# A change to a kernel

A Trainium2 kernel in raw Bass. Each change is traced through the code before it is run; then its result is given, and at the end why.

## The inputs

From the reference program:

~~~python
D_MODEL = 1024
BATCH = 1
SEQ = 256
DEPTH = 2
N_MEM = 256
D_FF = 2816
EPS = 1e-6
GLA_HEADS = 4
GLA_DK = D_MODEL // 2 // GLA_HEADS
GLA_DV = D_MODEL // GLA_HEADS
GLA_GATE_RANK = 16
GLA_GATE_TAU = 16.0
GLA_CHUNK = 64
MLA_HEADS = 8
MLA_Q_RANK = 384
MLA_KV_RANK = 256
MLA_NOPE = 128
MLA_ROPE = 64
MLA_DV = 128
ROPE_BASE = 10000.0
Q_BLOCK = 128
MEM_HEADS = 4
MEM_DH = 128
MEM_Q_WIDTH = MEM_HEADS * MEM_DH
MIX_WIDTH = D_MODEL + MEM_Q_WIDTH
GLA_WIDTHS = (GLA_HEADS * GLA_DK, GLA_HEADS * GLA_DK, GLA_HEADS * GLA_DV,
              GLA_GATE_RANK, GLA_HEADS * GLA_DV, MEM_Q_WIDTH)
GLA_IN = sum(GLA_WIDTHS)
GLA_SPLITS = tuple(int(c) for c in np.cumsum(GLA_WIDTHS)[:-1])
MLA_WIDTHS = (MLA_Q_RANK, MLA_KV_RANK, MLA_ROPE, MEM_Q_WIDTH)
MLA_IN = sum(MLA_WIDTHS)
MLA_SPLITS = tuple(int(c) for c in np.cumsum(MLA_WIDTHS)[:-1])
N_GLA = (DEPTH + 1) // 2
N_MLA = DEPTH // 2
RET_HEADS = 4
RET_QK_DIM = 128
RET_V_DIM = 256
MLSTM_HEADS = 4
MLSTM_QK_DIM = 128
def setup_inputs(seed=0):
    out = dict(first_inputs(seed))
    for name, value in second_inputs(seed + 1).items():
        if name != "x":
            out[name + "_2"] = value
    return out
def setup_inputs(seed=0):
    import zlib
    import numpy as np
    out = dict(_drawn_inputs(seed))
    spreads = {}
    factors = {'ffn1_norm': 3.849,
     'ffn2_norm': 5.106,
     'mix_norm': 2.693,
     'mem_norm': 8.0,
     'memq_norm': 8.0,
     'memk_norm': 8.0,
     'gla_b_alpha': 2.801,
     'gla_out_norm': 5.767,
     'mla_q_norm': 8.0,
     'mla_kv_norm': 8.0,
     'mla_qn_norm': 8.0,
     'mla_qr_norm': 8.0,
     'mla_kn_norm': 8.0,
     'mla_kr_norm': 8.0,
     'b_merge_2': 8.0,
     'conv_b_2': 8.0,
     'ret_norm_g_2': 26.29,
     'mlstm_norm_g_2': 190.991}
    for name, (base, spread) in spreads.items():
        noise = np.random.default_rng([zlib.crc32(name.encode()), seed]).standard_normal(out[name].shape)
        drawn = base * np.exp(spread * noise) if base else spread * noise
        out[name] = __import__('jax').numpy.asarray(drawn.astype(out[name].dtype))
    for name, factor in factors.items():
        out[name] = (out[name] * factor).astype(out[name].dtype)
    return out
~~~

## The kernel

This version passes the check below. Parts that the changes do not touch are left out, as marked.

~~~python
from contextlib import ExitStack
import numpy as np
import concourse.bass as bass
from concourse import mybir
F32 = mybir.dt.float32
F32R = mybir.dt.float32r
BF16 = mybir.dt.bfloat16
U32 = mybir.dt.uint32
ACT = mybir.ActivationFunctionType
ALU = mybir.AluOpType
AX_X = mybir.AxisListType.X
P = 128
# ... lines 13 to 65 left out
for _group in ((("ones", 128), ("ident", 128)),
               (("ones_half", 128), ("rope_swap", 128), ("chunk_scan", 1024), ("gla_mask", 256), ("causal", 384), ("cos_m", 256),
# ... lines 68 to 77 left out
def steps(*names):
    at = {name: i + 1 for i, name in enumerate(names)}
    return lambda name, n=0: n * len(names) + at[name]
def build(nc, d_slots, d_x, d_mem, d_params, d_params2, d_consts, d_lngb, d_out):
    with ExitStack() as ctx:
# ... lines 83 to 91 left out
        in_hi = sb("in_hi", [P, 12, T], F32R)
        in_lo = sb("in_lo", [P, 12, T], F32R)
# ... lines 94 to 98 left out
        ws = sb("ws", [P, 9 * 2048])
# ... lines 100 to 104 left out
        ps = ctx.enter_context(nc.psum_tensor("ps", [P, 8, 512], F32))
        def const(name):
            o, w = CONSTS[name]
            return consts[:, o:o + w]
# ... lines 109 to 131 left out
        def bcast(ap, n):
            return ap.unsqueeze(1).to_broadcast([ap.shape[0], n, ap.shape[1]])
        def flat(v):
            return v.rearrange("p a b -> p (a b)")
        ones, ones_half, ident = const("ones"), const("ones_half"), const("ident")
# ... lines 137 to 141 left out
        consts_set = sem("consts_set")
        evicted = sem("evicted")
# ... lines 144 to 157 left out
        rms_sq, rms_act, rms_pe, rms_dve = sem("rms_sq"), sem("rms_act"), sem("rms_pe"), sem("rms_dve")
        split_hi, split_lo = sem("split_hi"), sem("split_lo")
        gla_act, gla_dve, gla_pe, gla_turn = sem("gla_act"), sem("gla_dve"), sem("gla_pe"), sem("gla_turn")
        gla_stats, gla_ms, gla_log, gla_rstd = sem("gla_stats"), sem("gla_ms"), sem("gla_log"), sem("gla_rstd")
        att_act, att_dve, att_pe = ([sem(f"att_{e}{n}") for n in range(7)] for e in ("act", "dve", "pe"))
        att_masked, mla_sq = sem("att_masked"), sem("mla_sq")
        tok_sums, tok_log, tok_factor, tok_turned, tok_kept = (
            sem("tok_sums"), sem("tok_log"), sem("tok_factor"), sem("tok_turned"), sem("tok_kept"))
        mla_act, mla_dve, mla_pe, mla_turn = sem("mla_act"), sem("mla_dve"), sem("mla_pe"), sem("mla_turn")
# ... lines 167 to 185 left out
        def act_hi(act, c, r=0):
            j = c % RING
            act.wait_ge(raw_full[j], 16 * (c // RING + 1) + 16 * r)
            if c >= RING or not isinstance(r, int):
                act.wait_ge(slot_used, c - 2 + 3 * r)
            act.activation(whi[:, j], raw[:, j], ACT.Copy).then_inc(hi_ready, 1)
# ... lines 192 to 200 left out
        def pe_narrow(pe, j, k, at):
            w = whi[:, j, k * 256:k * 256 + P]
            pe.matmul(ps[:, 7, 0:T], w, in_hi[:, at], start=(k == 0), stop=False, skip_group_check=True)
            return pe.matmul(ps[:, 7, 0:T], w, in_lo[:, at], start=False, stop=(k == DT - 1), skip_group_check=True)
# ... lines 205 to 228 left out
        def pe_pair(pe, out, j, at=range(DT)):
            for m in range(2):
                for k in range(DT):
                    last = pe_weight(pe, out[:, m * T:(m + 1) * T], j, k * 256 + m * P, in_hi[:, at[k]], in_lo[:, at[k]],
                                     k == 0, k == DT - 1)
            return last
        def pe_pair_first(pe, out, j, at, ready):
            for k in range(DT):
                ready(k)
                for m in range(2):
                    last = pe_weight(pe, out[:, m * T:(m + 1) * T], j, k * 256 + m * P, in_hi[:, at[k]], in_lo[:, at[k]],
                                     k == 0 and m == 0, False)
            return last
        def pe_pairs_first(pe, outs, js, ready_hi, ready_lo):
            blocks = [(out[:, m * T:(m + 1) * T], j, m * P) for out, j in zip(outs, js) for m in range(2)]
            for k in range(DT):
# ... lines 245 to 251 left out
                for b, (out, j, o) in enumerate(blocks):
                    w = slice(k * 256 + o, k * 256 + o + P)
                    last = pe.matmul(out, whi[:, j, w], in_lo[:, k], start=False, stop=False, skip_group_check=True)
                    if k == DT - 1 and b % 2:
                        last.then_inc(slot_used, 1)
        def pe_wide_half(pe, out, j, g, t, at):
            a = slice(t * P, (t + 1) * P)
            for kk in range(4):
# ... lines 260 to 262 left out
                last = pe.matmul(out, in_lo[:, at[k], a], whi[:, j, w], start=False, stop=(k == DT - 1))
            return last
        def pe_wide(pe, outs, j, g, free=None, at=range(DT)):
            for t in range(2):
                if g == 0:
                    pe.wait_ge(evicted, free + t)
# ... lines 269 to 286 left out
        def dve_split(dve, n, src, hi, lo):
            dve.wait_ge(split_hi, n + 1)
            dve.tensor_tensor(lo, src, hi.bitcast(F32), ALU.subtract).then_inc(split_lo, 1)
        RA = steps("log", "factor")
        def act_rms_square(act, src, squares):
            act.activation(squares, src, ACT.Square).then_inc(rms_sq, 1)
        def act_rms_factor(act, n, sums, factor, dim, exact=False):
            act.wait_ge(rms_pe, n + 1)
            act.activation(factor, sums, ACT.Ln, scale=1.0 / dim, bias=eps[:, 0:1]).then_inc(rms_act, 1)
# ... lines 296 to 298 left out
            act.activation(factor, factor, ACT.Exp, scale=-0.5).then_inc(rms_act, 1)
# ... lines 300 to 310 left out
        def pool_squares(pool, n, ready, src, sq, step, done):
            first = n * (SQUARE_STEPS - 1)
            for i in range(4):
# ... lines 314 to 317 left out
                if i:
                    pool.wait_ge(step, first + 2 * i)
                    pool.tensor_tensor(sq[:, 0:2], sq[:, 0:2], v, ALU.add).then_inc(done if i == 3 else step, 1)
# ... lines 321 to 330 left out
        last_hi, last_lo = in_hi[:, 8:10], in_lo[:, 8:10]
# ... lines 332 to 415 left out
        def dve_tok_lo(dve, m, t):
            for h in range(2):
# ... lines 418 to 420 left out
                dve.tensor_tensor(in_lo[:, k, a], src, in_hi[:, k, a].bitcast(F32), ALU.subtract).then_inc(tok_lo, 1)
        def pe_tok_half(pe, out, w_hi, w_lo, t, pause=None, then=None):
            a, o = slice(t * P, (t + 1) * P), out[:, t * 256:(t + 1) * 256]
            for g in range(2):
# ... lines 425 to 430 left out
                for k in range(4 * g, 4 * g + 4):
                    w = slice(k * 256, k * 256 + 256)
                    last = pe.matmul(o, in_lo[:, k, a], w_hi[:, w], start=False, stop=(k == DT - 1), skip_group_check=True)
            return last
        def pe_first_pair(pe, outs, m, c, half):
            for t in range(2):
                a, o = slice(t * P, (t + 1) * P), outs[t]
                for g in range(2):
# ... lines 439 to 449 left out
                    for kk in range(4):
                        k, w = 4 * g + kk, slice(kk * 512, kk * 512 + 512)
                        last = pe.matmul(o, in_lo[:, k, a], w_hi[:, w], start=False, stop=(k == DT - 1), skip_group_check=True)
# ... lines 453 to 542 left out
        def dve_ffn_in(dve, f, gain, k):
            dve.wait_ge(fin_hi, DT * f + k + 1)
            dve.scalar_tensor_tensor(in_lo[:, k], x[:, k], par(gain, k), in_hi[:, k].bitcast(F32), ALU.mult, ALU.subtract)\
# ... lines 546 to 548 left out
        def act_first_squares(act):
            for i in range(4):
                act.activation(sq_ffn[:, 2 * i:2 * i + 2], x[:, 2 * i:2 * i + 2], ACT.Square).then_inc(first_sq, 1)
        def dve_first_sum(dve):
            dve.wait_ge(first_sq, 1)
            for i in range(1, 4):
# ... lines 555 to 557 left out
                dve.tensor_tensor(sq_ffn[:, 0:2], sq_ffn[:, 0:2], sq_ffn[:, 2 * i:2 * i + 2], ALU.add)\
# ... lines 559 to 675 left out
            if f in (3, 4):
                dve_first_lo(dve, FFN_END[f], 0)
            elif f < 3:
                dve_lo(dve, c + FFN_SLOTS, r3)
                dve_lo(dve, c + FFN_SLOTS + 1, r3)
        def dve_add(dve, i, slots, scale, then=None):
            for k in range(DT):
                if k == 6:
                    dve.wait_ge(slot_used, slots)
                elif k % 2 == 0:
                    dve.wait_ge(acc_bank, 3 * i + k // 2 + 1)
                dve.scalar_tensor_tensor(x[:, k], acc[:, k], scale, x[:, k], ALU.mult, ALU.add).then_inc(x_done, 1)
                if then is not None and k:
# ... lines 689 to 695 stand in the diff
        att_small = sb("att_small", [P, 7, 4, 8])
        def att_rows(n):
            return [att_small[:, n, i, 0:2 * ATT_HEADS[n]].rearrange("p (t h) -> p t h", t=2) for i in range(4)]
        def att_keys(n, t):
            return P if n in ATT_MLA and t == 0 else 2 * P
        def att_view(n, v):
            return v[:, 0:ATT_HEADS[n] * (384 if n in ATT_MLA else 512)].rearrange("p (h k) -> p h k", h=ATT_HEADS[n])
        def att_ps(n, b):
            return ps[:, b:b + ATT_HEADS[n], 0:384 if n in ATT_MLA else 512]
        def att_tile(n, v, t):
            return v[:, :, 0:256] if t else v[:, :, 256:256 + att_keys(n, 0)]
        def pe_scores(pe, n, b, products):
            for h in range(ATT_HEADS[n]):
                for t in range(2):
                    pairs = products(h, t)
                    for i, (q, k) in enumerate(pairs):
                        last = pe.matmul(att_tile(n, att_ps(n, b), t)[:, h], q, k[:, 0:att_keys(n, t)], start=(i == 0),
                                         stop=(i == len(pairs) - 1), skip_group_check=True)
# ... lines 714 to 722 stand in the diff
            last.then_inc(att_pe[n], 1)
        def pe_attend(pe, n, b, probs_t, value):
            out, src = banks(b, ATT_HEADS[n] // 2, ATT_HEADS[n], T), att_view(n, probs_t)
            pe.wait_ge(att_act[n], AA("copied"))
            for h in range(ATT_HEADS[n]):
                pe.matmul(out[:, h], value(h, 0), src[:, h, 0:T], start=True, stop=False, skip_group_check=True)
                o = out[:, h, P:T] if n in ATT_MLA else out[:, h]
                last = pe.matmul(o, value(h, 1), src[:, h, T:], start=False, stop=True, skip_group_check=True)
            last.then_inc(att_pe[n], 1)
        def dve_att_max(dve, n, b, probs):
            row_max, neg_max, _, _ = att_rows(n)
            src = att_ps(n, b)
            dve.wait_ge(att_pe[n], AP_("scores"))
            if n in ATT_MLA:
                dve.tensor_tensor(att_view(n, probs), src, bcast(const("causal"), ATT_HEADS[n]), ALU.add).then_inc(att_masked, 1)
                src = att_view(n, probs)
                dve.wait_ge(att_masked, ATT_MLA.index(n) + 1)
            for t in range(2):
                last = dve.tensor_reduce(row_max[:, t], att_tile(n, src, t), AX_X, ALU.max)
            last.then_inc(att_dve[n], 1)
            dve.wait_ge(att_dve[n], AD("max"))
            dve.tensor_scalar(neg_max, row_max, -ATT_SCALE[n], None, ALU.mult).then_inc(att_dve[n], 1)
        def act_att_exp(act, n, b, probs):
            _, neg_max, row_sum, _ = att_rows(n)
            out = att_view(n, probs)
            src = out if n in ATT_MLA else att_ps(n, b)
            act.wait_ge(att_dve[n], AD("neg"))
            for h in range(ATT_HEADS[n]):
                for t in range(2):
                    last = act.activation(att_tile(n, out, t)[:, h], att_tile(n, src, t)[:, h], ACT.Exp, scale=ATT_SCALE[n],
                                          bias=neg_max[:, t, h:h + 1], accum_out=row_sum[:, t, h:h + 1])
            last.then_inc(att_act[n], 1)
        def dve_att_scale(dve, n, probs):
            _, _, row_sum, row_rec = att_rows(n)
            dve.wait_ge(att_act[n], AA("exp"))
            dve.reciprocal(row_rec, row_sum).then_inc(att_dve[n], 1)
# ... lines 759 to 766 stand in the diff
        def act_att_parts(act, n, b, k0, at, m):
            act.wait_ge(att_pe[n], AP_("out"))
            act_split(act, banks(b, ATT_HEADS[n] // 2, ATT_HEADS[n], T)[:, k0:k0 + m], in_hi[:, at:at + m])
        def dve_att_parts(dve, n, sp, b, k0, at, m):
            dve_split(dve, sp, banks(b, ATT_HEADS[n] // 2, ATT_HEADS[n], T)[:, k0:k0 + m], in_hi[:, at:at + m], in_lo[:, at:at + m])
        def pe_out_part(pe, c, i, at, kk, ms):
            j = (c + i) % RING
            if kk == 0:
                pe.wait_ge(lo_ready, c + i + 1)
            a_hi, a_lo = in_hi[:, at[2 * i + kk]], in_lo[:, at[2 * i + kk]]
            for m in ms:
                last = pe_weight(pe, acc[:, m], j, kk * D + m * P, a_hi, a_lo, i == 0 and kk == 0 and m % 2 == 0, False)
            return last
        def pe_out_last(pe, c, at):
            i = WOUT_SLOTS - 1
            pe.wait_ge(lo_ready, c + i + 1)
            pe_acc_last(pe, (c + i) % RING, lambda kk: in_hi[:, at[2 * i + kk]], lambda kk: in_lo[:, at[2 * i + kk]])
        def pe_out(pe, c, i, at):
            pe.wait_ge(lo_ready, c + i + 1)
            pe_acc_slot(pe, (c + i) % RING, lambda kk: in_hi[:, at[2 * i + kk]], lambda kk: in_lo[:, at[2 * i + kk]])\
# ... lines 787 to 793 left out
        def dve_head_norm(dve, n, src, gain, factor):
            dve.wait_ge(rms_act, RA("factor", n))
            dve.scalar_tensor_tensor(src, src, par(gain), factor, ALU.mult, ALU.mult).then_inc(rms_dve, 1)
        mem, mem_y, mem_sq = view(6144, DT, T), view(8192, DT, T), view(14336, DT, T)
        mem_hi, mem_lo = in_hi[:, 0:DT], in_lo[:, 0:DT]
# ... lines 799 to 830 left out
        def pe_mem(pe, c, n, e):
            pe.wait_ge(mem_lo_ready, n + 1)
            for s in range(4):
                pe.wait_ge(lo_ready, c + s + 1)
                if s < 2:
                    if e + s >= 3:
                        pe.wait_ge(evicted, e + s - 2)
# ... lines 838 to 842 left out
        def act_mem(act, c, n, e):
            def evict(s):
# ... lines 845 to 849 left out
                if s < 2:
                    act.activation(flat(mem_k[:, 2 * s:2 * s + 2]), src, ACT.Copy).then_inc(evicted, 1)
                else:
                    act.activation(mem_v[:, s - 2], src, ACT.Copy).then_inc(evicted, 1)
            act_log_exp(act)
            for i in range(4):
                act.wait_ge(x_done, DT * 3 * n + 2 * i + 2)
                act.activation(sq_main[:, 2 * i:2 * i + 2], x[:, 2 * i:2 * i + 2], ACT.Square).then_inc(mix_sq, 1)
# ... lines 858 to 861 left out
            act.wait_ge(rms_dve, RMS_MIX[n] + 1)
# ... lines 863 to 871 left out
            act.wait_ge(evicted, e + 4)
            act_rms_square(act, flat(mem_k), memk_sq)
            act_log(act)
        def pool_mix_squares(pool, n):
            pool.wait_ge(mix_sq, 4 * n + 1)
            for i in range(1, 4):
# ... lines 878 to 880 left out
                pool.tensor_tensor(sq_main[:, 0:2], sq_main[:, 0:2], sq_main[:, 2 * i:2 * i + 2], ALU.add)\
                    .then_inc(mix_step if i < 3 else rms_sq, 1)
        def dve_mem(dve, c, n):
            dve_lo(dve, c + 2)
            dve_lo(dve, c + 3)
            dve.wait_ge(rms_act, RA("factor", RMS_MIX[n]))
            for k in range(DT):
                last = dve.scalar_tensor_tensor(y_main[:, k], x[:, k], par(f"mix_norm{n}", k), stat[:, :], ALU.mult, ALU.mult)
            last.then_inc(rms_dve, 1)
            dve_split(dve, SPLIT_MIX[n], y_main[:, 0:4], in_hi[:, 8:12], in_lo[:, 8:12])
# ... lines 891 to 895 left out
            dve_split(dve, SPLIT_MIX[n] + 1, y_main[:, 4:6], in_hi[:, 0:2], in_lo[:, 0:2])
            dve_split(dve, SPLIT_MIX[n] + 2, y_main[:, 6:8], in_hi[:, 2:4], in_lo[:, 2:4])
        def pe_mix_tile(pe, n, k):
            if k in (0, 4, 6):
                pe.wait_ge(split_lo, SPLIT_MIX[n] + {0: 1, 4: 2, 6: 3}[k])
        RMS_MIX, RMS_MEMK, RMS_MEMQ, RMS_KV, RMS_CQ = (0, 3), (1, 4), (2, 5), 6, 7
        RMS_CHUNK = 8
        SPLIT_MIX, SPLIT_MEMO = (0, 8), (6, 13)
        SPLIT_GLA, SPLIT_LAT = 3, 11
        SPLIT_B2, SPLITS2 = 19, 10
        E_MEM, E_IN, E_B2 = (0, 18), (4, 22), 27
        W_MEM, W_GLA, W_B2, W_LAYER2 = (0, 5), 1, 6, 8
        assert E_IN[0] + 14 == E_MEM[1] and E_IN[1] + MLA_IN_SLOTS == E_B2
        GA = steps("low", "abs", "exp", "log", "en", "e", "e_last", "e_b", "decay")
        GD = steps("z", "min", "scan", "d_ref", "qe", "ke", "d_last", "k1", "qi", "k2", "k3a", "k3b",
                   "k2b", "masked", "scores", "gated0", "gated1")
        GP = steps("z", "scores", "out")
# ... lines 913 to 929 left out
        w_alpha = const("w_alpha")
        def chunks(v):
            return v.rearrange("p (g c) -> p g c", c=GLA_C)
        def last_of(v, i):
            return chunks(v)[:, :, i:i + 1].to_broadcast([P, 16, GLA_C])
# ... lines 935 to 941 left out
        def pe_gla(pe):
            c = L0_IN
            def run(a, b):
                for s in range(a, b):
                    pe.wait_ge(lo_ready, c + s + 1)
                    pe.wait_ge(evicted, E_IN[0] + s - 3)
# ... lines 948 to 989 left out
            pe.wait_ge(gla_dve, GD("scores"))
            pe.wait_ge(evicted, E_IN[0] + S_R - 1)
# ... lines 992 to 1012 left out
            pe.wait_ge(evicted, E_MEM[1])
            pe.wait_ge(rms_dve, RMS_MEMQ[0] + 1)
            pe_scores(pe, 0, 4, lambda h, t: [(g_qm[:, h, t * P:(t + 1) * P], mem_k[:, h])])
            turn_out(1)
            pe.wait_ge(split_lo, SPLIT_GLA + 1)
            out(0, (0, 1, 4, 5))
            out(1, (0, 1, 4, 5))
            pe.wait_ge(split_lo, SPLIT_GLA + 3)
# ... lines 1021 to 1026 left out
            pe.wait_ge(split_lo, SPLIT_MEMO[0] + 1)
            pe_out(pe, L0_OUT, 4, GLA_OUT_AT)
            pe.wait_ge(split_lo, SPLIT_MEMO[0] + 2)
            pe_out_last(pe, L0_OUT, GLA_OUT_AT)
        def act_gla(act):
# ... lines 1032 to 1034 left out
            def copy(s, out, func=ACT.Copy):
# ... lines 1036 to 1038 left out
                act.activation(out, src if len(out.shape) == 2 else pair(src), func).then_inc(evicted, 1)
            def wide(s, q, t, out, func=ACT.Copy):
# ... lines 1041 to 1044 left out
                act.activation(out[:, t, 512 * (q % 2):512 * (q % 2) + 512], ps[:, 4 + (E_IN[0] + s + t - 1) % 3, :], func)\
                    .then_inc(evicted, 1)
# ... lines 1047 to 1057 left out
            act.wait_ge(gla_act, GA("exp"))
# ... lines 1059 to 1068 left out
            act.wait_ge(evicted, E_IN[0] + S_V - 1)
# ... lines 1070 to 1086 left out
            act.wait_ge(rms_dve, RMS_MEMQ[0] + 1)
# ... lines 1088 to 1115 left out
        def dve_gla(dve):
# ... lines 1117 to 1123 left out
            for h in range(HEADS):
                last = dve.tensor_scalar(g_z[:, h * T:(h + 1) * T], z_ps[:, h], par("b_alpha", h), None, ALU.add)
# ... lines 1126 to 1130 left out
            dve.tensor_tensor_scan(g_b, const("chunk_scan"), g_z, 0.0, ALU.mult, ALU.add).then_inc(gla_dve, 1)
# ... lines 1132 to 1136 left out
            dve.wait_ge(evicted, E_IN[0] + S_QM - 1)
# ... lines 1138 to 1168 left out
            dve.wait_ge(gla_pe, GP("scores"))
            dve.wait_ge(gla_dve, GD("k2b"))
            for h in range(HEADS):
                last = dve.copy_predicated(g_sc[:, h, 0:256], const("gla_mask").bitcast(U32), ps[:, h, 0:256])
# ... lines 1173 to 1194 left out
            dve.tensor_tensor(g_ms[:, :], g_ms[:, :], g_mv[:, :, 1], ALU.add).then_inc(gla_ms, 1)
            lo(13)
            def gated(t, pair_):
                dve.wait_ge(evicted, E_IN[0] + S_R + 2 * pair_ + t)
# ... lines 1199 to 1203 left out
            def out_lo(g):
                dve.wait_ge(split_hi, SPLIT_GLA + 1 + 2 * g)
                for d in range(2):
                    last = dve.scalar_tensor_tensor(gla_places(in_lo, g, d), gla_turned(g, d), par("gla_out", d),
                                                    gla_places(in_hi, g, d).bitcast(F32), ALU.mult, ALU.subtract)
                last.then_inc(split_lo, 1 + g)
# ... lines 1210 to 1227 left out
        MA = steps("v0", "v1")
        MP = steps("k0", "v0")
        MD = steps("kr_s", "kr_c", "kr_turned", "copy0", "copy1", "copy2", "copy3", "qr_s", "copy4", "qr_c", "qr_turned")
        MT = steps("kr", "qr")
        m_in = view(0, 10, T)
        m_qm, m_lat, m_kr = view(0, 4, T), view(1024, 6, T), view(1536, T)
        m_qn, m_qr, m_kn, m_v = view(2560, 8, T), view(4608, 4, T), view(5632, 8, T), view(7680, 2, 1024)
        m_lat_sq, m_lat_factor = view(9728, 6, T), view(11776, 3, T)
        m_qm_sq, m_qm_factor = view(13824, 1024), view(14848, 1024)
        m_sq, m_factor = [view(9728, 1024), view(10752, 1024)], [view(11776, 1024), view(12800, 1024)]
# ... lines 1238 to 1242 left out
        def pair_bank(n):
            return (0, 2, 6, 4, 6, 4)[n - 1]
        def pair_probs(n):
            if n < 3:
                return mem_probs[n - 1]
            return m_probs[(n - 1) % 2], m_probs_t[(n - 1) % 2]
        KV, KR, CQ = (0, 2, "mla_kv", 256), (2, 1, "kr", 64), (3, 3, "mla_q", 384)
        KV_AT, CQ_AT = (4, 5), (6, 7, 8)
        kv_sums, kr_sums, cq_sums = (ps[:, 7, 0:T], ps[:, 7, T:2 * T], ps[:, 6, 0:T])
        CHUNKS = [(flat(m_kn[:, 0:4]), "kn", 128), (flat(m_kn[:, 4:8]), "kn", 128), (flat(m_qr), "qr", 64),
                  (flat(m_qn[:, 0:4]), "qn", 128), (flat(m_qn[:, 4:8]), "qn", 128)]
        TOK = (0, 1, 3, 4)
        m_tok = view(14848, 1024), view(12800, 1024)
# ... lines 1256 to 1261 stand in the diff
            return banks(2 * (i % 2), 2, 1024)
        def wait_chunk(engine, i):
            if i in (0, 5):
                engine.wait_ge(mla_pe, MP("v0" if i else "k0"))
            else:
                engine.wait_ge(slot_used, L1_UP + (None, 1, 2, 3, 4, None, 5)[i])
        def pe_mla(pe):
            c = L1_IN
            def run(a, b):
                for s in range(a, b):
                    pe.wait_ge(lo_ready, c + s + 1)
                    pe.wait_ge(evicted, E_IN[1] + s - 2)
                    pe_pair(pe, ps[:, 4 + (E_IN[1] + s) % 3, :], (c + s) % RING, MIX_AT).then_inc(slot_used, 1)
            pe.wait_ge(lo_ready, c + 1)
            pe.wait_ge(evicted, E_IN[1] - 2)
# ... lines 1277 to 1279 left out
            pe_head_norm(pe, RMS_MEMQ[1], m_qm_sq, memq_sums)
# ... lines 1281 to 1288 left out
            def chunk(i):
                out = chunk_ps(i)
                u = (0, 0, 1, 2, 3, 4, 4)[i]
                pe.wait_ge(lo_ready, c + u + 1)
                if i >= 2:
                    pe.wait_ge(mla_dve, MD(f"copy{i - 2}"))
                j = (c + u) % RING
                if i in TOK:
                    places = KV_AT if i < 2 else CQ_AT
                    for t in range(2):
                        o, a = out[:, t * 512:(t + 1) * 512], slice(t * P, (t + 1) * P)
                        for k, at in enumerate(places):
                            first = k * 1024 + 512 * i if i < 2 else k * 512
                            w = slice(first, first + 512)
                            pe.matmul(o, in_hi[:, at, a], whi[:, j, w], start=(k == 0), stop=False)
                            pe.matmul(o, in_hi[:, at, a], wlo[:, j, w], start=False, stop=False)
                            last = pe.matmul(o, in_lo[:, at, a], whi[:, j, w], start=False, stop=(k == len(places) - 1))
                elif i < 5:
                    for m in range(4):
                        for k, at in enumerate(CQ_AT):
                            last = pe_weight(pe, out[:, m * T:(m + 1) * T], j, (m * 3 + k) * P, in_hi[:, at], in_lo[:, at],
                                             k == 0, k == len(CQ_AT) - 1)
                else:
                    a = slice((i - 5) * P, (i - 4) * P)
                    for half in range(2):
                        o = out[:, half * 512:half * 512 + 512]
                        for k, at in enumerate(KV_AT):
                            w = slice(k * 1024 + half * 512, k * 1024 + half * 512 + 512)
                            pe.matmul(o, in_hi[:, at, a], whi[:, j, w], start=(k == 0), stop=False)
                            pe.matmul(o, in_hi[:, at, a], wlo[:, j, w], start=False, stop=False)
                            last = pe.matmul(o, in_lo[:, at, a], whi[:, j, w], start=False, stop=(k == 1))
                last.then_inc(mla_pe if i in (0, 5) else slot_used, 1)
            def sums(i):
                pe_head_norm(pe, RMS_CHUNK, m_sq[i % 2], chunk_sums(i), ones_half, (mla_sq, i + 1))
# ... lines 1323 to 1329 left out
            def scores(n):
                if n >= 3:
                    pe.wait_ge(split_lo, SPLIT_MEMO[1] + n - 2)
# ... lines 1333 to 1348 left out
                    return m_v[:, m, h * P:(h + 1) * P]
                pe_attend(pe, n, pair_bank(n), pair_probs(n)[1], value)
            def out(i, kk, ms=range(DT)):
                if kk == 0:
                    pe.wait_ge(split_lo, SPLIT_MEMO[1] + i + 1)
                return pe_out_part(pe, L1_OUT, i, MLA_OUT_AT, kk, ms)
            pe.wait_ge(rms_dve, RMS_MEMK[1] + 1)
            pe.wait_ge(rms_dve, RMS_MEMQ[1] + 1)
            scores(1)
            scores(2)
            pe.wait_ge(rms_sq, RMS_KV + 1)
            latent_sums(kv_sums, KV)
            latent_sums(kr_sums, KR).then_inc(rms_pe, 1)
            c = L1_IN
# ... lines 1363 to 1375 stand in the diff
            pe.wait_ge(rms_act, RA("log", RMS_CQ))
            chunk(1)
            attend(2)
            pe.wait_ge(split_lo, SPLIT_LAT + 2)
            chunk(2)
            pe.wait_ge(split_lo, SPLIT_MEMO[1] + 1)
            turn_chunk(0)
            chunk(3)
            pe.wait_ge(split_lo, SPLIT_MEMO[1] + 2)
            turn_chunk(1)
            pe.wait_ge(tok_kept, 1)
            sums(2)
            chunk(4)
            pe.wait_ge(tok_kept, 2)
            turn_chunk(3)
            pe.wait_ge(rms_act, RA("log", RMS_CHUNK))
            pe.wait_ge(rms_dve, RMS_CHUNK + 1)
            for i in range(2):
                last = pe.matmul(ps[:, i, :], const("rope_swap"), flat(m_qr)[:, 512 * i:512 * i + 512], start=True, stop=True)
            last.then_inc(mla_turn, 1)
            chunk(5)
            pe.wait_ge(mla_dve, MD("qr_s"))
            turn_chunk(4)
            chunk(6)
# ... lines 1400 to 1402 left out
            scores(3)
# ... lines 1404 to 1407 left out
            for n in range(3, 7):
                turn(n)
                if n < 6:
                    scores(n + 1)
# ... lines 1412 to 1414 left out
            pe.wait_ge(split_lo, SPLIT_MEMO[1] + 6)
            pe_out_last(pe, L1_OUT, MLA_OUT_AT)
        def act_mla(act):
            c = L1_IN
            def copy(s):
                act.wait_ge(slot_used, c + s + 1)
                act.activation(flat(m_in[:, 2 * s:2 * s + 2]), ps[:, 4 + (E_IN[1] + s) % 3, :], ACT.Copy).then_inc(evicted, 1)
            c = L1_UP
            def factor(i):
                q = TOK.index(i)
                act.wait_ge(tok_sums, q + 1)
                act.activation(tok_r[:, q], tok_ms[:, q], ACT.Ln, scale=1.0 / 128, bias=eps[:, 0:1]).then_inc(tok_log, 1)
                act.wait_ge(tok_log, q + 1)
                act.activation(tok_r[:, q], tok_r[:, q], ACT.Exp, scale=-0.5).then_inc(tok_factor, 1)
            def keep(i):
                act.wait_ge(tok_turned, TOK.index(i) + 1)
                act.activation(CHUNKS[i][0], chunk_sums(i), ACT.Copy, scale=par(CHUNKS[i][1])).then_inc(tok_kept, 1)
            def value(t):
                wait_chunk(act, 5 + t)
                act.activation(m_v[:, t], chunk_ps(5 + t), ACT.Copy).then_inc(mla_act, 1)
            def square(i):
                if i in TOK:
                    wait_chunk(act, i)
                    src = chunk_ps(i)
# ... lines 1439 to 1445 stand in the diff
                act_att_turned(act, n, pair_bank(n), pair_probs(n)[1])
            def parts(n):
                act_att_parts(act, n, pair_bank(n), 0, PAIR_AT[n - 1], 2)
            def latent_factor(n, groups):
                act.wait_ge(rms_pe, n + 1)
                for i, out, group in groups:
                    last = act.activation(m_lat_factor[:, i], out, ACT.Ln, scale=1.0 / group[3], bias=eps[:, 0:1])
                last.then_inc(rms_act, 1)
                act.wait_ge(rms_act, RA("log", n))
                i, m = groups[0][0], len(groups)
                act.activation(m_lat_factor[:, i:i + m], m_lat_factor[:, i:i + m], ACT.Exp, scale=-0.5).then_inc(rms_act, 1)
            c = L1_IN
            act_hi(act, c + 2)
            copy(0)
# ... lines 1460 to 1462 left out
            act.wait_ge(evicted, E_IN[1] + 2)
            act_rms_square(act, flat(m_qm), m_qm_sq)
# ... lines 1465 to 1467 left out
            act_hi(act, c + 5)
            copy(3)
            act.wait_ge(evicted, E_IN[1] + 4)
            act.wait_ge(rms_dve, RMS_MEMK[1] + 1)
            act_rms_square(act, m_lat[:, 0:3], m_lat_sq[:, 0:3])
            act_hi(act, c + 6)
            exp(1)
            latent_factor(RMS_KV, ((0, kv_sums, KV), (1, kr_sums, KR)))
            exp(2)
            act.wait_ge(rms_dve, RMS_KV + 1)
            act_split(act, m_lat[:, 0:2], in_hi[:, 4:6])
            copy(4)
            act.wait_ge(evicted, E_B2)
# ... lines 1481 to 1492 stand in the diff
            parts(2)
            factor(1)
            act_hi(act, c + 3)
            keep(0)
            square(2)
            act_hi(act, c + 4)
            square(3)
            keep(1)
            factor(3)
            act_rms_factor(act, RMS_CHUNK, chunk_sums(2), m_factor[0], CHUNKS[2][2])
            act_hi(act, c + 5)
            square(4)
            keep(3)
            factor(4)
# ... lines 1507 to 1510 left out
            exp(3)
            act_hi(act, L1_OUT + 2)
            for n in range(3, 7):
                turned(n)
                if n < 6:
                    exp(n + 1)
                parts(n)
                act_hi(act, L1_OUT + n)
            act_hi(act, L1_OUT + 7)
        def dve_mla(dve):
            c = L1_IN
            c = L1_UP
            def copy(i):
                wait_chunk(dve, i)
                dve.tensor_copy(CHUNKS[i][0], chunk_ps(i)).then_inc(mla_dve, 1)
            def norm(i):
# ... lines 1527 to 1533 stand in the diff
                dve.wait_ge(tok_factor, q + 1)
                if i > 2:
                    dve.wait_ge(tok_turned, 5 - i)
                dve.tensor_tensor(m_tok[i % 2].rearrange("p (g f) -> p g f", f=P),
                                  chunk_ps(i).rearrange("p (g f) -> p g f", f=P),
                                  tok_r[:, q].unsqueeze(2).to_broadcast([P, 8, P]), ALU.mult).then_inc(mla_dve, 1)
            def att_max(n):
                dve_att_max(dve, n, pair_bank(n), pair_probs(n)[0])
            def scale(n):
                dve_att_scale(dve, n, pair_probs(n)[0])
            def parts(n):
                dve_att_parts(dve, n, SPLIT_MEMO[1] + n - 1, pair_bank(n), 0, PAIR_AT[n - 1], 2)
            def latents(n, groups):
                dve.wait_ge(rms_act, RA("factor", n))
                for i, (k0, m, gain, _) in groups:
                    for k in range(m):
                        last = dve.scalar_tensor_tensor(m_lat[:, k0 + k], m_lat[:, k0 + k], par(gain, k), m_lat_factor[:, i],
                                                        ALU.mult, ALU.mult)
                last.then_inc(rms_dve, 1)
            c = L1_IN
            dve_lo(dve, c + 2)
            dve_head_norm(dve, RMS_MEMK[1], flat(mem_k), "memk1", memk_factor)
            dve_lo(dve, c + 3)
            dve_lo(dve, c + 4)
            dve_head_norm(dve, RMS_MEMQ[1], flat(m_qm), "memq1", m_qm_factor)
            dve_lo(dve, c + 5)
            att_max(1)
            att_max(2)
            dve_lo(dve, c + 6)
            latents(RMS_KV, ((0, KV), (1, KR)))
            scale(1)
            dve_split(dve, SPLIT_LAT, m_lat[:, 0:2], in_hi[:, 4:6], in_lo[:, 4:6])
# ... lines 1566 to 1573 stand in the diff
                r = slice(64 * i, 64 * i + 64)
                last = dve.tensor_tensor(m_kr2[r, i], m_kr[r], m_kr_t[r], ALU.add)
# ... lines 1576 to 1582 stand in the diff
            scale_tok(1)
            parts(2)
            copy(2)
            dve_lo(dve, c + 3)
            dve_lo(dve, c + 4)
            reduce(3)
            scale_tok(3)
            norm(2)
            reduce(4)
            dve.wait_ge(mla_turn, MT("qr"))
            dve.tensor_tensor(m_qr_t, banks(0, 2, 4, T), bcast(const("sin_m"), 4), ALU.mult).then_inc(mla_dve, 1)
            scale_tok(4)
            dve.tensor_tensor(m_qr, m_qr, bcast(const("cos_m"), 4), ALU.mult).then_inc(mla_dve, 1)
            dve.wait_ge(mla_dve, MD("qr_c"))
            dve.tensor_tensor(m_qr, m_qr, m_qr_t, ALU.add).then_inc(mla_dve, 1)
# ... lines 1598 to 1620 left out
        ones_row = ones[0:4, 0:1].to_broadcast([4, T])
# ... lines 1622 to 1695 left out
        def dve_head_lo(dve, n, sp, gain, k0, m, at):
            dve.wait_ge(split_hi, sp + 1)
            for k in range(k0, k0 + m):
                last = dve.scalar_tensor_tensor(in_lo[:, at + k - k0], head_turned(n, k), gain(k),
                                                in_hi[:, at + k - k0].bitcast(F32), ALU.mult, ALU.subtract)
            last.then_inc(split_lo, 1)
# ... lines 1702 to 1708 left out
        def dve_ln_add(dve, l, i, v, new, t, part):
            dve.scalar_tensor_tensor(v, v, DEEP_ALPHA, new, ALU.mult, ALU.add).then_inc(ln_sum, 1)
# ... lines 1711 to 1718 left out
        def dve_ln_tok(dve, l, which, t, stats, parts):
# ... lines 1720 to 1729 left out
            for h in range(2):
                v = x_tok[:, t, h]
                dve.wait_ge(ln_centred, 2 * q + h + 1)
                dve.scalar_tensor_tensor(v, v, ln_r[:, t:t + 1], b[:, h], ALU.mult, ALU.add).then_inc(y_done, 1)
        TD = steps(*(f"{s}{p}" for p in range(4) for s in ("cos", "sin", "turned")), "scores", "gated")
        TP = steps("scores", "out")
        r_q, r_k = r_qk[:, 0:4], r_qk[:, 4:8]
        r_o = view(12288, 2, 1024)
        LA = steps("i", "f", "i_low", "f_low", "abs", "exp", "log", "en", "aT", "conv0", "conv1", "conv2", "conv3", "decays")
        LD = steps("i_sum", "f_sum", "logf", "b", "a", "m", "nm", *(f"conv{g}_{d}" for g in range(4) for d in range(4)), "x", "scores",
                   "neg_den", "denom", "recip", "gated")
        LP_ = steps("aT", "scores", "out")
# ... lines 1742 to 1745 left out
        XD = steps("ret0", "ret1", "ret2", "ret3", *(f"{s}{i}" for i in range(4) for s in ("ml", "mix")))
# ... lines 1747 to 1750 left out
        def bank2(s):
            return ps[:, 4 + (E_B2 + pair2(s)) % 3, :]
        def dve_entry(dve, t, h):
# ... lines 1754 to 1756 left out
            dve.scalar_tensor_tensor(v, ps[:, 2 * t + h, :], 0.5, v, ALU.mult, ALU.add).then_inc(y_done, 1)
# ... lines 1758 to 1760 left out
        def layer2_pe(pe, l):
# ... lines 1762 to 1764 left out
            def run(a, b):
                for s in range(a, b):
                    pe.wait_ge(lo_ready, B2 + s + 1 + 3 * r3)
                    pe.wait_ge(evicted, E_B2 + pair2(s) - 2 + er)
                    pe_pair(pe, bank2(s), (B2 + s) % RING).then_inc(slot_used, 1)
            def wide(a, g):
                pe.wait_ge(lo_ready, B2 + a + g + 1 + 3 * r3)
                pe_wide(pe, (bank2(a), bank2(a + 1)), (B2 + a + g) % RING, g, E_B2 + pair2(a) - 2 + er)
            n = 2 * l
            pe.wait_ge(evicted, E_B2 + er - 1)
# ... lines 1775 to 1785 left out
            pe.wait_ge(ret_dve, TD("scores", l))
            pe.wait_ge(evicted, E_B2 + pair2(S_MQK) + er)
# ... lines 1788 to 1807 left out
            pe.wait_ge(ml_dve, LD("scores", l))
# ... lines 1809 to 1828 left out
            def parts(at):
                def ready(k):
                    if k in at:
                        pe.wait_ge(split_lo, sp + at[k])
                return ready
            for i in proj(B2_RET, 0, RET_AT, parts({0: 1, 4: 2, 6: 3})):
                if i == 0:
                    pe.wait_ge(evicted, E_B2 + PAIRS2 + er)
# ... lines 1837 to 1844 left out
            for k in range(DT):
                ready(k)
                w = slice(k * 256, k * 256 + 256)
                for t in range(2):
# ... lines 1849 to 1852 left out
                    last = pe.matmul(o, in_lo[:, k, a], whi[:, c % RING, w], start=False, stop=False, skip_group_check=True)
# ... lines 1854 to 1866 left out
        def layer2_act(act, l):
# ... lines 1868 to 1877 left out
            def copy(s, out, func=ACT.Copy):
# ... lines 1879 to 1881 left out
                act.activation(out, src, func).then_inc(evicted, 1)
            def copy_turned(s):
# ... lines 1884 to 1888 left out
                act.activation(r_swap[64:128, p], pair(bank2(s))[0:64], ACT.Copy).then_inc(evicted, 1)
            def merge_gate(s, out, i):
# ... lines 1891 to 1894 left out
                last.then_inc(evicted, 1)
# ... lines 1896 to 1900 left out
            def wide(s, q, t, out, func=ACT.Copy):
# ... lines 1902 to 1905 left out
                act.activation(out[:, t, 512 * (q % 2):512 * (q % 2) + 512], bank2(s + t), func).then_inc(evicted, 1)
# ... lines 1907 to 1928 left out
            act.wait_ge(ml_act, LA("exp", l))
# ... lines 1930 to 2019 left out
        def layer2_dve(dve, l):
# ... lines 2021 to 2026 left out
            def turn(p):
                v, w = r_qk[:, 2 * p:2 * p + 2], r_swap[:, 2 * p:2 * p + 2]
                dve.wait_ge(evicted, E_B2 + pair2(S_RQK) + p + 1 + er)
                dve.tensor_tensor(v, v, bcast(const("cos_r"), 2), ALU.mult).then_inc(ret_dve, 1)
                dve.tensor_tensor(w, w, bcast(const("sin_r"), 2), ALU.mult).then_inc(ret_dve, 1)
                dve.wait_ge(ret_dve, TD(f"sin{p}", l))
                dve.tensor_tensor(v, v, w, ALU.add).then_inc(ret_dve, 1)
            def conv(g):
                dve.wait_ge(evicted, E_B2 + pair2(S_MQK) + g + 1 + er)
                for d in range(4):
                    if d:
                        dve.wait_ge(ml_dve, LD(f"conv{g}_{d - 1}", l))
                    for m in (2 * g, 2 * g + 1):
# ... lines 2040 to 2042 left out
                        else:
                            last = dve.scalar_tensor_tensor(l_c[:, m, d:T], l_qk[:, m, 0:T - d], w, l_c[:, m, d:T],
                                                            ALU.mult, ALU.add)
# ... lines 2046 to 2070 left out
            dve.tensor_tensor(rows[0:4, ROW_I], rows[0:4, ROW_I], rows[0:4, ROW_B], ALU.add).then_inc(ml_dve, 1)
            dve.tensor_tensor(rows[0:4, ROW_F], rows[0:4, ROW_F], rows[0:4, ROW_M], ALU.add).then_inc(ml_dve, 1)
# ... lines 2073 to 2076 left out
            dve.tensor_tensor_scan(rows[0:4, ROW_B], ones_row, rows[0:4, ROW_F], 0.0,
                                   ALU.mult, ALU.add).then_inc(ml_dve, 1)
# ... lines 2079 to 2088 left out
            dve.wait_ge(ret_pe, TP("scores", l))
            dve.tensor_tensor(scores2, ps[:, 0:4, 0:384], const("ret_decay").rearrange("p (h c) -> p h c", h=HEADS), ALU.mult)\
# ... lines 2091 to 2108 left out
            mask = const("ml_mask")
# ... lines 2110 to 2119 left out
            dve.wait_ge(ml_pe, LP_("scores", l))
            dve.scalar_tensor_tensor(scores2, ps[:, 0:4, 0:384], 128 ** -0.5, scores2, ALU.mult, ALU.mult).then_inc(ml_dve, 1)
            lo(21)
            dve.wait_ge(evicted, E_B2 + pair2(S_MO) + er)
# ... lines 2124 to 2134 left out
            dve.wait_ge(ml_dve, LD("recip", l))
# ... lines 2136 to 2141 left out
            dve.wait_ge(evicted, E_B2 + pair2(S_GA) + er)
# ... lines 2143 to 2150 left out
            def ret_out(i):
                v = gate_a[:, 2 * i:2 * i + 2]
                dve.wait_ge(slot_used, B2_RET + i + 1 + 3 * r3)
                dve.wait_ge(evicted, E_B2 + pair2(S_GB) + er)
                dve.tensor_tensor(v, v, pair(ps[:, i, :]), ALU.mult).then_inc(mix_dve, 1)
            def mix(i):
                v, w = gate_a[:, 2 * i:2 * i + 2], gate_b[:, 2 * i:2 * i + 2]
                dve.wait_ge(slot_used, B2_ML + i + 1 + 3 * r3)
                dve.wait_ge(evicted, E_B2 + PAIRS2 + er)
                dve.tensor_tensor(w, w, pair(ps[:, 4 + i, :]), ALU.mult).then_inc(mix_dve, 1)
                dve.wait_ge(mix_dve, XD(f"ml{i}", l))
                dve.tensor_tensor(v, v, w, ALU.add).then_inc(mix_dve, 1)
            def mix_lo(i):
                k = slice(2 * i, 2 * i + 2)
                dve_split(dve, sp + 6 + i, gate_a[:, k], in_hi[:, k], in_lo[:, k])
            OUT_ORDER = ((0, 0), (0, 1), (1, 0), (1, 1), (2, 0), (3, 0), (2, 1), (3, 1))
            def out(i, t):
# ... lines 2168 to 2172 left out
                dve_ln_add(dve, l, OUT_ORDER.index((i, t)) + 1, v, ps[:, out_bank(i, t), t * 256:(t + 1) * 256], t, i)
# ... lines 2174 to 2222 left out
        def layer2_pool(pool, l):
# ... lines 2224 to 2227 left out
            pool.dma_start(m_all, m_dram[l].rearrange("h t -> (h t)").unsqueeze(0).to_broadcast([P, HEADS * T])
# ... lines 2229 to 2231 left out
            pool.wait_ge(split_lo, sp + 10)
# ... lines 2233 to 2399 left out
def _constants():
# ... lines 2401 to 2410 left out
    before = (i[:, None] <= i[None]).astype(f)
# ... lines 2412 to 2415 left out
    put("rope_swap", (i[:, None] == (i[None] ^ 32)).astype(f))
# ... lines 2417 to 2419 left out
    for h in range(4):
        inside = np.exp(gamma[h] * np.maximum(rel, 0)).astype(f) * before
        dec.append(np.concatenate([inside, inside, np.exp(gamma[h] * (rel + 128)).astype(f)], axis=1))
# ... lines 2423 to 2483 left out
        for name, src in (("ffn1_norm", "ffn1_norm"), ("ffn2_norm", "ffn2_norm"), ("mix_norm", "mix_norm"),
                          ("mem_norm", "mem_norm"), ("memq", "memq_norm"), ("memk", "memk_norm")):
# ... lines 2486 to 2511 left out
~~~

## The check

Each version is built for the chip and then run in the instruction-level simulator with its race detector on. The run must end, and the outputs must be finite and agree with the reference within bounds. A version can fail by a data race, a semaphore race, a deadlock, NaN or inf, wrong values, a read of memory that it has not written, or a refusal by the build. The simulator fills memory that was never written with NaN and refuses most reads of bytes that still belong to an earlier tile.

## Change 1, to the kernel above

~~~diff
--- before.py
+++ after.py
@@ -689,7 +689,7 @@
                     then(k - 1)
             if then is not None:
                 then(DT - 1)
-        AP_, AD, AA = steps("scores", "turned", "out"), steps("max", "neg", "recip", "probs"), steps("exp", "copied")
+        AP_, AD, AA = steps("scores", "turned", "out"), steps("max", "neg", "recip", "probs0", "probs1"), steps("exp", "copied")
         ATT_MLA = (3, 4, 5, 6)
         ATT_SCALE = (128 ** -0.5,) * 3 + ((128 + 64) ** -0.5,) * 4
         ATT_HEADS = (HEADS, 2, 2, 2, 2, 2, 2)
@@ -714,9 +714,9 @@
             last.then_inc(att_pe[n], 1)
         def pe_turn(pe, n, b, probs):
             out, src = att_ps(n, b), att_view(n, probs)
-            pe.wait_ge(att_dve[n], AD("probs"))
-            for h in range(ATT_HEADS[n]):
-                for t in range(2):
+            for t in range(2):
+                pe.wait_ge(att_dve[n], AD(f"probs{t}"))
+                for h in range(ATT_HEADS[n]):
                     for m in range(att_keys(n, t) // P):
                         o = m * 256 + (t - (n in ATT_MLA and m)) * P
                         last = pe.transpose(out[:, h, o:o + P], att_tile(n, src, t)[:, h, m * P:(m + 1) * P], ident)
@@ -759,8 +759,8 @@
             dve.wait_ge(att_dve[n], AD("recip"))
             for t in range(2):
                 v = att_tile(n, att_view(n, probs), t)
-                last = dve.tensor_tensor(v, v, row_rec[:, t].unsqueeze(2).to_broadcast([P, ATT_HEADS[n], att_keys(n, t)]), ALU.mult)
-            last.then_inc(att_dve[n], 1)
+                dve.tensor_tensor(v, v, row_rec[:, t].unsqueeze(2).to_broadcast([P, ATT_HEADS[n], att_keys(n, t)]), ALU.mult)\
+                    .then_inc(att_dve[n], 1)
         def act_att_turned(act, n, b, probs_t):
             act.wait_ge(att_pe[n], AP_("turned"))
             act.activation(att_view(n, probs_t), att_ps(n, b), ACT.Copy).then_inc(att_act[n], 1)
@@ -1256,6 +1256,8 @@
         tok_ms, tok_r = sb("tok_ms", [P, 4, 8]), sb("tok_r", [P, 4, 8])
         MLA_OUT_AT = (10, 11, 0, 1, 2, 3, 4, 5, 6, 7, 8, 9)
         memq_sums = banks(2, 2, 1024)
+        def chunk_sq(i):
+            return m_sq[i % 2] if i else m_qm_sq
         def chunk_ps(i):
             return banks(4 + 2 * (i % 2), 2, 1024)
         def chunk_sums(i):
@@ -1363,13 +1365,13 @@
             run(4, 5)
             c = L1_UP
             turn(1)
+            pe.wait_ge(rms_dve, RMS_KV + 1)
+            pe.matmul(kv_sums, const("rope_swap"), m_kr, start=True, stop=True).then_inc(mla_turn, 1)
+            pe.wait_ge(split_lo, SPLIT_LAT + 1)
+            chunk(0)
+            pe.wait_ge(evicted, E_B2)
             pe.wait_ge(rms_sq, RMS_CQ + 1)
             latent_sums(cq_sums, CQ).then_inc(rms_pe, 1)
-            pe.wait_ge(rms_dve, RMS_KV + 1)
-            pe.matmul(kv_sums, const("rope_swap"), m_kr, start=True, stop=True).then_inc(mla_turn, 1)
-            pe.wait_ge(evicted, E_B2)
-            pe.wait_ge(split_lo, SPLIT_LAT + 1)
-            chunk(0)
             attend(1)
             turn(2)
             pe.wait_ge(mla_dve, MD("kr_s"))
@@ -1439,7 +1441,7 @@
                 else:
                     act.wait_ge(mla_dve, MD(f"copy{i}"))
                     src = CHUNKS[i][0]
-                act.activation(m_sq[i % 2], src, ACT.Square).then_inc(mla_sq, 1)
+                act.activation(chunk_sq(i), src, ACT.Square).then_inc(mla_sq, 1)
             def exp(n):
                 act_att_exp(act, n, pair_bank(n), pair_probs(n)[0])
             def turned(n):
@@ -1481,12 +1483,12 @@
             act_rms_square(act, m_lat[:, 3:6], m_lat_sq[:, 3:6])
             c = L1_UP
             turned(1)
+            act_hi(act, c + 2)
+            square(0)
             latent_factor(RMS_CQ, ((2, cq_sums, CQ),))
+            factor(0)
             act.wait_ge(rms_dve, RMS_CQ + 1)
             act_split(act, m_lat[:, 3:6], in_hi[:, 6:9])
-            act_hi(act, c + 2)
-            square(0)
-            factor(0)
             turned(2)
             parts(1)
             square(1)
@@ -1527,7 +1529,7 @@
                 dve_head_norm(dve, RMS_CHUNK, CHUNKS[i][0], CHUNKS[i][1], m_factor[i % 2])
             def reduce(i):
                 dve.wait_ge(mla_sq, i + 1)
-                dve.tensor_reduce(tok_ms[:, TOK.index(i)], m_sq[i % 2].rearrange("p (g f) -> p g f", f=P), AX_X, ALU.add)\
+                dve.tensor_reduce(tok_ms[:, TOK.index(i)], chunk_sq(i).rearrange("p (g f) -> p g f", f=P), AX_X, ALU.add)\
                     .then_inc(tok_sums, 1)
             def scale_tok(i):
                 q = TOK.index(i)
@@ -1566,8 +1568,6 @@
             scale(2)
             dve.wait_ge(mla_turn, MT("kr"))
             dve.tensor_tensor(m_kr_t, kv_sums, const("sin_m"), ALU.mult).then_inc(mla_dve, 1)
-            latents(RMS_CQ, ((2, CQ),))
-            dve_split(dve, SPLIT_LAT + 1, m_lat[:, 3:6], in_hi[:, 6:9], in_lo[:, 6:9])
             dve.tensor_tensor(m_kr, m_kr, const("cos_m"), ALU.mult).then_inc(mla_dve, 1)
             dve.wait_ge(mla_dve, MD("kr_c"))
             for i in range(2):
@@ -1576,7 +1576,9 @@
             last.then_inc(mla_dve, 1)
             c = L1_UP
             reduce(0)
+            latents(RMS_CQ, ((2, CQ),))
             scale_tok(0)
+            dve_split(dve, SPLIT_LAT + 1, m_lat[:, 3:6], in_hi[:, 6:9], in_lo[:, 6:9])
             dve_lo(dve, c + 2)
             reduce(1)
             parts(1)
~~~

### Trace

1. The hunks in the diff's order.
 - `AD` becomes five steps: max 1, neg 2, recip 3, probs0 4, probs1 5.
 - `pe_turn` loops t outermost and waits once per t on `att_dve[n]`.
 - `dve_att_scale` increments `att_dve[n]` after each t.
 - `chunk_sq(i)` is new: `m_qm_sq` (ws columns 13824 to 14848) for i = 0, otherwise `m_sq[i % 2]`.
 - `pe_mla`: the rope matmul and `chunk(0)` move ahead of `latent_sums(cq_sums, CQ)`, and the `E_B2` wait moves behind `chunk(0)`.
 - `square` writes `chunk_sq(i)`.
 - `act_mla`: `act_hi(c + 2)` and `square(0)` go before `latent_factor(RMS_CQ)`; `factor(0)` goes before the CQ split.
 - `reduce` reads `chunk_sq(i)`.
 - `dve_mla`: the CQ `latents` goes after `reduce(0)`, and its split after `scale_tok(0)`.

2. Count of `att_dve[n]`. VectorE gives max 1, neg 2, reciprocal 3, first multiply 4, second 5. Each n has its own semaphore and one engine raises it. PE waits for 4, transposes t = 0, then waits for 5. No printed line still names `AD("probs")`. Whether a left-out line does cannot be seen.

3. Does PE at t = 0 read bytes that VectorE is writing? `att_tile` for t = 0 is columns 256 onward, and for t = 1 columns 0:256. The t = 1 multiply touches only the latter, so the two are disjoint. For n = 1 the transposes land at o = 0 and 256 for t = 0, and at 128 and 384 for t = 1. For n = 3, t = 0 gives 0, while t = 1 gives 128 and 256 + (1 - 1)·128 = 256. Every slot is written once, as before. Nothing accumulates in those banks.
 The multiply uses SBUF only, so there is no PSUM collision. `exp`, which read the score banks for n = 1, finished before recip. For n = 3 the banks' reader was the masking add, which is earlier still.

4. Is the final increment still last? `last` is now the transpose for t = 1, last head, last m. The Trainium skill's TensorE page says matmuls complete in program order, so `AP_("turned")` covers all of them.

5. Does `chunk(0)` overwrite a bank that still has to be evicted? It writes banks 4 and 5. The copies use 4 + (22 + s) % 3: s = 0..4 gives banks 5, 6, 4, 5, 6. The needed count is therefore evicted 26 (s = 3), not 27.
 The remaining wait is `split_lo, SPLIT_LAT + 1`. That increment comes from the VectorE split, which needs `act_split(act, m_lat[:, 0:2], ...)`, issued after `act.wait_ge(evicted, E_IN[1] + 4)`, which is 26. The chain supplies the order.
 Bank 6 is written by `latent_sums(cq_sums, CQ)`, still behind `evicted, E_B2` = 27 and `rms_sq`.

6. Bank 7. The rope matmul rewrites `kv_sums` after `rms_dve, RMS_KV + 1`. That follows the latents, which follow the ScalarE logs of both sums. `chunk(1)` writes banks 6 and 7 after `MD("kr_s")` and `RA("log", RMS_CQ)`; both waits remain, and each now ends its reader as before. VectorE reading bank 7 during `chunk(0)` is on a different bank.

7. Weight slots. `chunk(0)` needs `lo_ready` for L1_UP, converted as L1_IN + 5, because MLA_IN_SLOTS = 27 - 22 = 5. `act_hi(L1_UP + 2)` waits for `slot_used` L1_UP, which `run(4, 5)` supplies before `turn(1)`. Neither depends on a moved item.

8. Is there a cycle?
 - PE: turn(1), rope, chunk(0), CQ sums, attend(1), turn(2), chunk(1).
 - ScalarE: turned(1), act_hi, square(0) [chunk(0)], CQ factor [CQ sums], factor(0) [reduce(0)], CQ split [latents], turned(2).
 - VectorE: scale(1), KV split, scale(2), kr steps [rope], reduce(0) [square(0)], latents [CQ factor], scale_tok(0) [factor(0)], CQ split [ScalarE split].
 
 The CQ squares are before `turned(1)`, so the PE wait on `rms_sq` is met. Each bracket names an item reached without a later one. There is no cycle.

9. Counter meanings. `mla_dve` still runs kr_s, kr_c, kr_turned, then `scale_tok(0)` as copy0. The kr add waits for count kr_c, which covers kr_s too. The in-place `m_kr` multiply is behind `mla_turn`, so PE's read is over. `split_hi` and `split_lo` keep LAT = 11, LAT + 1 = 12, MEMO = 13, since `parts(1)` follows on both engines. `rms_act`, `rms_dve`, `rms_pe`, `mla_sq` and the tok counters keep their sequences.

10. Square buffers. `m_lat_sq[:, 3:6]` is columns 10496 to 11264. The old target `m_sq[0]`, 9728 to 10752, would hit it now that `square(0)` no longer waits for the CQ sums. The new target, 13824 to 14848, does not. `square(1)` writes 10752 to 11776, which does overlap, but ScalarE has by then passed `rms_pe` in `latent_factor(RMS_CQ)`, so PE's reads are complete. `square(2)` goes to `m_sq[0]`, no longer read by `reduce(0)`.

11. Who else holds 13824 to 14848? Its old data are the memory-query squares, read by `pe_head_norm(pe, RMS_MEMQ[1], m_qm_sq, ...)` on PE long before `chunk(0)`. `square(0)` waits for `mla_pe`, and PE completes in order. `reduce(0)` waits for `mla_sq` 1 and reads the same `chunk_sq(0)`, shape 8 × 128. `m_tok[0]` begins at 14848, `m_tok[1]` ends at 13824 and `m_factor[1]` ends at 13824: adjacent, not overlapping. The addresses of `mem_probs`, `m_probs`, `m_kr_t` and `m_kr2` are in left-out lines 1238 to 1242. A `mem_probs` buffer there would be overwritten before `attend(1)`; no printed line shows it.

12. Factors and latents. `m_lat_factor[:, 2]` is 12288 to 12544. `scale_tok(0)` writes 14848 onward, and `scale_tok(1)` 12800 onward, after the latents. `tok_r` is separate. `scale_tok(0)` and `square(0)` both read banks 4 and 5 from different engines; `tok_factor` follows `factor(0)`, `tok_sums` and `mla_sq`, so they do not meet. `chunk(2)` rewrites those banks only after copy0, and it reads `in_hi[:, 6:9]` after `SPLIT_LAT + 2`.

13. Weighing. All counts and banks close on printed lines. The riskiest access is `square(0)` into `m_qm_sq`, ordered after the old reader by `wait_chunk(act, 0)`; the residual doubt is the unseen placement of the probability buffers. Next is `chunk(0)` without the `E_B2` wait, closed by `act.wait_ge(evicted, E_IN[1] + 4)`. The forecast is that the check is passed.

Verdict before the run: it passes the check (chance of passing: 82 in 100).

### Result

The version passed the check. It also gave the right result on a Trainium2 chip.

## Why change 1 passed

A near version failed with a data race:

~~~text
RaceCondition: Single-core race (core 0)
WRITE(ws) without proper synchronization with prior op READ(ws) which is PE instruction #6217, but this WRITE is only synchronized with PE instructions through #6216.
Prior Instruction I-6995 :  PE Matmult wait:S[rms_sq]>=8 out=[dt.float32@ps_set+3072:[[4096, 128], [1, 256]]] in=[dt.float32@ws_set+10496:[[18432, 128], [1, 256]], dt.float32@consts_set:[[3200, 128], [1, 128]]] start_tensor_calc=True stop_tensor_calc=False tile_size=(128, 128) tile_position=(0, 0) 
[cut]
~~~

From that version to this one:

~~~diff
--- before.py
+++ after.py
@@ -1257,4 +1257,6 @@
         MLA_OUT_AT = (10, 11, 0, 1, 2, 3, 4, 5, 6, 7, 8, 9)
         memq_sums = banks(2, 2, 1024)
+        def chunk_sq(i):
+            return m_sq[i % 2] if i else m_qm_sq
         def chunk_ps(i):
             return banks(4 + 2 * (i % 2), 2, 1024)
@@ -1440,5 +1442,5 @@
                     act.wait_ge(mla_dve, MD(f"copy{i}"))
                     src = CHUNKS[i][0]
-                act.activation(m_sq[i % 2], src, ACT.Square).then_inc(mla_sq, 1)
+                act.activation(chunk_sq(i), src, ACT.Square).then_inc(mla_sq, 1)
             def exp(n):
                 act_att_exp(act, n, pair_bank(n), pair_probs(n)[0])
@@ -1528,5 +1530,5 @@
             def reduce(i):
                 dve.wait_ge(mla_sq, i + 1)
-                dve.tensor_reduce(tok_ms[:, TOK.index(i)], m_sq[i % 2].rearrange("p (g f) -> p g f", f=P), AX_X, ALU.add)\
+                dve.tensor_reduce(tok_ms[:, TOK.index(i)], chunk_sq(i).rearrange("p (g f) -> p g f", f=P), AX_X, ALU.add)\
                     .then_inc(tok_sums, 1)
             def scale_tok(i):
~~~

The easiest break is the scratch for `square(0)`. `m_lat_sq` is `view(9728, 6, T)`, so its CQ part, `m_lat_sq[:, 3:6]`, covers ws columns 10496 to 11264. `m_sq[0]` covers 9728 to 10752. The two share 10496 to 10752.

The change puts `chunk(0)` before `latent_sums(cq_sums, CQ)` on PE and `square(0)` before `latent_factor(RMS_CQ, ...)` on ScalarE. `square(0)` waits only for `chunk(0)`, so nothing orders it after the PE reads of the CQ squares.

The near version still used `m_sq[i % 2]`. Its message names PE instruction #6217, waiting for `rms_sq` >= 8, which is `RMS_CQ + 1`, and reading ws at 10496, while the write was synchronized only through #6216. The writing instruction is cut, but the only write that the repair moves is that of `square(0)`, and the repaired version passed; #6216 is likely the end of `chunk(0)`.

Here `return m_sq[i % 2] if i else m_qm_sq` sends the squares to 13824 to 14848, and `reduce(0)` reads the same view. Later squares use `m_sq` only after the `rms_pe` wait in `latent_factor(RMS_CQ, ...)`. In the passing kernel before the change, that wait stood ahead of `square(0)`. The rule, that one engine's write needs proper synchronization with another engine's earlier reads of its bytes, comes from the message.

The trace in hindsight. The forecast was right. Step 10 decided it: it computed the overlap of `m_lat_sq[:, 3:6]` with `m_sq[0]`, saw that `square(0)` no longer waits for the CQ sums, and cleared `m_sq[1]` through the `rms_pe` wait. Step 11 left open whether a probability buffer placed in left-out lines shares 13824 to 14848; the passing run with the race detector on, and the right result on the chip, show that no such sharing does harm in this program, not where the buffers lie. Step 2 left open whether an unseen line still names `AD("probs")`; the build and run show none that breaks it.

To carry over. When a producer is moved ahead of a stage whose wait used to order it, compare the column ranges of its scratch view with every view still being read by that stage, and check that the consumer follows the scratch to its new place.
